# A change to a kernel

A Trainium2 kernel in raw Bass. Each change is traced through the code before it is run; then its result is given, and at the end why.

## The inputs

From the reference program:

~~~python
D_MODEL = 1024
BATCH = 1
SEQ = 512
DEPTH = 2
GRID_W = 64
CTX_LEN = 256
N_MIXERS = 2
NORM_EPS = 1e-6
MLA_HEADS = 8
QK_NOPE = 128
QK_ROPE = 64
V_DIM = 128
Q_LORA = 256
KV_LORA = 128
MLA_WIDTH = MLA_HEADS * V_DIM
MLA_IN_WIDTH = Q_LORA + KV_LORA + QK_ROPE + MLA_WIDTH
ROPE_AXIS_DIM = QK_ROPE // 2
ROPE_THETA = 10000.0
Q_BLOCK = 128
FOURIER_WIDTH = D_MODEL
FOURIER_GROUPS = 8
FOURIER_GROUP_DIM = FOURIER_WIDTH // FOURIER_GROUPS
N_MLA_LAYERS = (DEPTH + 1) // 2
N_FOURIER_LAYERS = DEPTH // 2
ADA_STD = 0.5 * D_MODEL ** -0.5
DEPTH_2 = 1
MOBA_HEADS = 8
MOBA_HEAD_DIM = 64
MOBA_BLOCK = 256
MOBA_TOPK = 3
MOBA_Q_CHUNK = 32
GLA_HEADS = 4
GLA_DK = D_MODEL // 2 // GLA_HEADS
GLA_DV = D_MODEL // GLA_HEADS
GLA_GATE_RANK = 16
GLA_GATE_TAU = 16.0
GLA_CHUNK = 64
T5_BUCKETS = 32
T5_MAX_DIST = 128
D_FF = 4 * D_MODEL
EPS = 1e-6
MOBA_WIDTH = MOBA_HEADS * MOBA_HEAD_DIM
GLA_K_WIDTH = GLA_HEADS * GLA_DK
GLA_V_WIDTH = GLA_HEADS * GLA_DV
D_IN = sum(IN_SPLIT_SIZES)
def setup_inputs(seed=0):
    out = dict(first_inputs(seed))
    for name, value in second_inputs(seed + 1).items():
        if name != "x":
            out[name + "_2"] = value
    return out
def setup_inputs(seed=0):
    import zlib
    import numpy as np
    out = dict(_drawn_inputs(seed))
    spreads = {}
    factors = {'ctx': 7.263,
     'norm_g': 8.0,
     'b_ada': 3.451,
     'mla_g_qa': 8.0,
     'mla_g_kva': 8.0,
     'moba_q_norm_g_2': 8.0,
     'moba_k_norm_g_2': 8.0,
     'gla_gate_bias_2': 4.037,
     'gla_out_norm_g_2': 3.493,
     't5_bias_2': 3.232}
    for name, (base, spread) in spreads.items():
        noise = np.random.default_rng([zlib.crc32(name.encode()), seed]).standard_normal(out[name].shape)
        drawn = base * np.exp(spread * noise) if base else spread * noise
        out[name] = jnp.asarray(drawn.astype(out[name].dtype))
    for name, factor in factors.items():
        out[name] = (out[name] * factor).astype(out[name].dtype)
    return out
~~~

## The kernel

This version passes the check below. Parts that the changes do not touch are left out, as marked.

~~~python
import math
from contextlib import ExitStack
import numpy as np
import concourse.bass as bass
from concourse import mybir
P = 128
T = 512
TC = 256
TK = T + TC
D = 1024
KC = D // P
TT = T // P
# ... lines 13 to 35 left out
A0, G1, HD, MO, FG, FZ, FO, MV, MK, MS, BM, GK, GG, BG, WO, FF = (
# ... lines 37 to 93 left out
def build(nc, d):
# ... lines 95 to 99 left out
    with ctx:
# ... lines 101 to 116 left out
        IDENT = at("ident", 152, [P, P])
# ... lines 118 to 120 left out
        ONES = at("ones", 153, [P, P])
# ... lines 122 to 128 left out
        RSC = at("row_rstd", 154.6875, [P, 8])
# ... lines 130 to 139 left out
        UCH = at("uc_hi", 88, [P, KC, TC], f32r)
        UCL = at("uc_lo", 96, [P, KC, TC], f32r)
        DIAG = at("rstd_diag", 168, [P, TT, P])
        AROW = [at(f"ada_row{n}", 164 - 2 * n, [2, T]) for n in range(2)]
        AROW += [at("ada_row2", 166, [4, T]), at("ada_row3", 204, [2, T])]
        XSQ = at("x_squares", 104, [P, KC, T])
        CSQ = at("ctx_squares", 104, [P, KC, TC])
# ... lines 147 to 153 left out
        CRSTD = at("ctx_rstd", 170, [P, TC])
        XSUM, CSUM = at("x_square_sum", 171, [P, T]), at("ctx_square_sum", 173, [P, TC])
        CTX = at("ctx_features", 174, [P, KC, TC])
# ... lines 157 to 191 left out
        def m_slot(q):
            return slice(P * (q * (q + 1) // 2), P * ((q + 1) * (q + 2) // 2))
# ... lines 194 to 200 left out
        def low_parts(m):
            return [(QLO[m], slice(0, T))] if m < MH - 1 else [(QLO7[0], slice(0, 3 * P)), (QLO7[1], slice(3 * P, T))]
        def low_block(m, q):
            return QLO[m][:, q * P:(q + 1) * P] if m < MH - 1 else QLO7[0][:, q * P:(q + 1) * P] if q < 3 else QLO7[1][:]
        HEAD_ROWS = (slice(0, MD), slice(MD, 2 * MD))
# ... lines 206 to 242 left out
        PB = ctx.enter_context(nc.psum_tensor("psum", [P, 8 * T], f32))
        def bank(b, n=T, o=0):
            return PB[:, b * T + o:b * T + o + n]
# ... lines 246 to 278 left out
        in_sum = sem("x_then_ctx_square_sum")
        q_hi1 = sem("second_quarter_hi")
        in_sq = sem("x_then_ctx_squares")
        f_add, ADDED0 = sem("ff_added"), 0
        q_lo1, mod_done = sem("second_quarter_lo_then_rstd_diag"), sem("mod0_done_then_down_hi")
        ada_row = sem("ada_rows_copied")
        u0_e, u0_hi, u0_lo = sem("u0_e"), sem("u0_hi"), sem("u0_lo")
        spread_mm = sem("bias_then_sums_and_rstd_spread")
        bias_row = sem("bias_row_done_then_down_lo_by_vector")
        bias_out = sem("bias_stored")
        link_s = sem("vector_steps")
# ... lines 290 to 295 left out
        kv_raw = [sem("kv_up_loaded0"), sem("kv_up_loaded1")]
# ... lines 297 to 301 left out
        norm = {k: sem(f"norm_{k}") for k in ("h", "sq", "acc", "ss", "sqrt", "rstd", "e", "hi", "lo")}
        HALVES = (slice(0, HALF), slice(HALF, T))
        N0 = 4 + 2 * 4
        def so_far(n, k):
            if n == 0:
                return 0
            first = {"acc": N0 + 2, "h": N0, "sq": N0, "ss": 2, "sqrt": 2, "rstd": 2}.get(k, 2 * KC)
            return first + {"acc": KC + 2, "ss": 1, "sqrt": 1, "rstd": 1}.get(k, KC) * (n - 1)
# ... lines 310 to 405 left out
        def unit_out(j, u):
            if u == TURNED:
                return PB[:, T:T + TK]
            if u == K_CTX:
                return bank(0 if j else 7, TC)
# ... lines 411 to 420 left out
        K_GAIN = slice(ROW["k_norm"], ROW["k_norm"] + 1)
# ... lines 422 to 430 left out
        def _(sp):
# ... lines 432 to 443 left out
            def load_tile(t0, i, j, src, k, per=4):
                if t0 or j >= 2:
                    sp.wait_ge(lo_done, tile_no(t0 - 1, i, j, per))
                sp.dma_start(RAW[:, j % 2, :].rearrange("p (k n) -> p k n", k=k), src.rearrange("(k p) n -> p k n", p=P))\
                    .then_inc(raw_full[j % 2], 16)
            def key_rope_tile():
                sp.wait_ge(lo_done, 2)
                cols = RAW[:, 1, :].rearrange("p (k n) -> p k n", k=KC)
                src = d["mla_w_in"][:, 3 * P:3 * P + ROPE].rearrange("(k p) n -> p k n", p=P)
                sp.dma_start(cols[:, :, 0:ROPE], src).then_inc(kv_raw[1], 16)
                sp.dma_start(cols[:, :, ROPE:P], src).then_inc(raw_full[1], 16)
            def load(t0, n, w, c0):
                if n == 1:
                    for j in range(4):
                        load_tile(t0, None, j, w[:, c0 + j * P:c0 + (j + 1) * P], KC)
                else:
                    with sp.Fori(0, n) as i:
                        for j in range(4):
                            load_tile(t0, i, j, w[:, bass.ds(4 * P * i + (c0 + j * P), P)], KC)
            def gate_tile(r):
                c0 = QL + KVL + ROPE + r * P
                load_tile(G1 + r - r % 4, None, r % 4, d["mla_w_in"][:, c0:c0 + P], KC)
            load_tile(A0, None, 0, d["mla_w_in"][:, 0:P], KC)
            load_tile(A0, None, 1, d["mla_w_in"][:, P:2 * P], KC)
            sp.dma_start(CTX[:], d["ctx"].rearrange("(k p) n -> p k n", p=P)).then_inc(s_ctx, 16)
            sp.dma_start(COS[:], d["rope_cos"]).then_inc(s_mask, 16)
            sp.dma_start(SIN[:], d["rope_sin"]).then_inc(s_mask, 16)
            sp.dma_start(HPICK[:], d["head_pick"]).then_inc(s_mask, 16)
            def gate_load(r):
                sp.dma_start(ada_source(r)[:], ada_weights(4 + r)).then_inc(s_adaw[r % 2], 16)
            load_tile(A0, None, 2, d["mla_w_in"][:, 2 * P:3 * P], KC)
# ... lines 475 to 483 stand in the diff
                .then_inc(bias_out, 16)
            gate_tile(2)
            gate_tile(3)
            sp.wait_ge(tile_done, 4)
            gate_load(2)
            gate_tile(4)
            sp.wait_ge(ada_used, 2)
            gate_load(3)
            for r in range(5, 8):
                gate_tile(r)
            def head_weights(h):
                sp.wait_ge(lo_done, HD + h - 1)
                slot = h % 2
                cols = RAW[:, slot, 0:512].rearrange("p (k n) -> p k n", k=2)
                up = d["mla_w_qup"][:, 192 * h:192 * (h + 1)].rearrange("(k p) n -> p k n", p=P)
                sp.dma_start(RAW[:, slot, 512:768], d["mla_w_kvup"][:, 256 * h:256 * (h + 1)]).then_inc(kv_raw[slot], 16)
                if h % 2 == 0:
                    pair = d["mla_w_qup"][:, 192 * h + 192 + NOPE:192 * h + 384].rearrange("(k p) n -> p k n", p=P)
                    sp.dma_start(cols[:, :, NOPE + ROPE:256], pair).then_inc(kv_raw[slot], 16)
                sp.dma_start(cols[:, :, 0:192], up).then_inc(raw_full[slot], 16)
            for h in range(HEADS):
                head_weights(h)
            def out_tile(j):
                load_tile(MO + j - j % 4, None, j % 4, d["mla_w_out"][:, j * P:(j + 1) * P], KC)
            for j in range(4):
                out_tile(j)
            sp.wait_ge(s_mm, 4 * HEADS)
            gate_load(4)
            out_tile(4)
            sp.wait_ge(un_mm, unit_mm_no(LAST, O_LAT))
# ... lines 514 to 582 left out
            def store(m, half, done):
                sp.wait_ge(f_add, ADDED0 + done)
                cols = slice(half * T, (half + 1) * T)
# ... lines 586 to 597 left out
        def _(pool):
# ... lines 599 to 601 left out
            def clear_sum(n):
                pool.memset(ACC[:, 0:T // 2], 0.0).then_inc(norm["acc"], 1)
                pool.memset(ACC[:, T // 2:T], 0.0).then_inc(norm["acc"], 1)
                pool.wait_ge(norm["acc"], so_far(n, "acc") + 2)
            def add_square(n, c, slot):
                pool.wait_ge(norm["sq"], so_far(n, "sq") + c + 1)
                pool.wait_ge(norm["acc"], so_far(n, "acc") + c + 2)
                pool.tensor_tensor(ACC[:], ACC[:], SQ[:, slot, :], ALU.add).then_inc(norm["acc"], 1)
            for j in range(4):
                split_lo(A0, None, j)
# ... lines 612 to 624 left out
            def add_half_square(n, cols):
                pool.wait_ge(norm["sq"], n + 1)
                pool.wait_ge(norm["acc"], n + 2)
                pool.tensor_tensor(ACC[:, cols], ACC[:, cols], SQ[:, n % 2, cols], ALU.add).then_inc(norm["acc"], 1)
# ... lines 629 to 700 left out
        def _(act):
            def split_hi(t0, i, j, per=4):
                act.wait_ge(raw_full[j % 2], raw_count(t0, i, j, per))
                act.activation(WH[:, j, :], RAW[:, j % 2, :], ACT.Copy).then_inc(hi_done, 1)
            act.dma_start(T5[:], d["t5_bias_2"]).then_inc(s_t5, 16)
            act.dma_start(HOT[0:BUCKETS, :], d["bucket_hot"]).then_inc(s_t5, 16)
            act.dma_start(HOT[BUCKETS:BUCKETS + 1, :], d["mask_row"][0:1, :]).then_inc(s_t5, 16)
            act.dma_start(IDENT[:], d["identity"]).then_inc(s_const, 16)
            act.wait_ge(ones_set, 2)
            act.activation(DUMMY[:, 0:1], EPST[:], ACT.Silu)
            act.wait_ge(s_cols, 16)
            for n in range(2):
                act.activation(CACT[:, :, n], COLS[:, 8 * n:8 * n + 8], ACT.Silu).then_inc(cact_done, 1)
            act.wait_ge(cact_done, 2)
            act.activation(CSPLIT[:, :, 0:2], CACT[:], ACT.Copy).then_inc(cact_done, 1)
            act.activation(DUMMY[:, 0:1], EPST[:], ACT.Sqrt)
            def x_squares(n):
                act.wait_ge(s_x[n // 2], 16)
                act.activation(XSQ[:, 2 * n:2 * n + 2, :], HT[:, 2 * n:2 * n + 2, :], ACT.Square).then_inc(in_sq, 1)
            def ada_row_copy(n, q, done):
                act.wait_ge(ada_mm, done)
                act.activation(AROW[n][:], ada_row_bank(q)[0:4 if q == 1 else 2, :], ACT.Copy).then_inc(ada_row, 1)
            def second_hi(n):
                act.activation(QHI[:, 2 * n:2 * n + 2, :], AQ[1][:, 2 * n:2 * n + 2, :], ACT.Copy).then_inc(q_hi1, 1)
            ada_row_copy(0, 0, 1)
            act.wait_ge(s_adaq[1], 16)
            second_hi(0)
            second_hi(1)
            ada_row_copy(1, 2, 2)
            second_hi(2)
            second_hi(3)
            x_squares(0)
            x_squares(1)
# ... lines 734 to 742 stand in the diff
            split_hi(A0, None, 0)
            for c in range(4):
                lat_hi(c)
                if c == 0:
                    split_hi(A0, None, 1)
            ada_row_copy(3, 3, 5)
            act.wait_ge(s_ctx, 16)
            act.wait_ge(in_sum, 1)
            for n in range(2):
                act.activation(CSQ[:, 4 * n:4 * n + 4, :], CTX[:, 4 * n:4 * n + 4, :], ACT.Square).then_inc(in_sq, 1)
# ... lines 753 to 762 stand in the diff
                act.activation(SQ[:, j, :], bank(j), ACT.Square).then_inc(a_sq, 1)
            for c in range(KC):
                act.wait_ge(u0_e, KC + c + 1)
                act.activation(UCH[:, c, :], E[:, c % 2, 0:TC], ACT.Identity, bias=ADAC[:, c:c + 1]).then_inc(u0_hi, 1)
            for j in range(4):
                if j >= 2:
                    act.wait_ge(tile_done, j + 1)
                if j == 2:
                    act.wait_ge(a_ss, 2)
                    act.activation(CK[:, 0:TC], bank(4, TC), ACT.Copy)
                    act.activation(SQ[:, 1, 0:TC], bank(4, TC), ACT.Square).then_inc(a_sq, 1)
                    act.activation(SQ[:, 0, :], bank(2), ACT.Square).then_inc(a_sq, 1)
                    act.activation(CK[:, TC:TK], bank(2), ACT.Copy).then_inc(a_raw, 1)
                elif j == 3:
                    act.activation(KP[:, 0:TC], bank(5, TC), ACT.Copy).then_inc(a_raw, 1)
                split_hi(G1, None, j)
                if j == 2:
                    act.activation(RQ[:], bank(6), ACT.Sqrt, scale=1.0 / QL, bias=EPST[:]).then_inc(a_sqrt, 1)
            act.wait_ge(a_ss, 4)
            act.activation(RKV[:, 0:TC], bank(4, TC, TC), ACT.Sqrt, scale=1.0 / KVL, bias=EPST[:])
            act.activation(RKV[:, TC:TK], bank(6), ACT.Sqrt, scale=1.0 / KVL, bias=EPST[:]).then_inc(a_sqrt, 1)
            def head_hi(h):
                act.wait_ge(kv_raw[h % 2], 16 * (h // 2 + 2) if h % 2 else 32 * (h // 2 + 1))
                act.wait_ge(raw_full[h % 2], raw_count(HD, None, h))
                act.activation(WH[:, h % 4, 0:768], RAW[:, h % 2, 0:768], ACT.Copy).then_inc(hi_done, 1)
            act.wait_ge(ada_used, 1)
            for r in range(7):
                act.wait_ge(tile_done, G1 + r + 1)
                act.activation(SG[:, r, :], bank(r % 4), ACT.Silu)
                if r < 4:
                    split_hi(G1 + 4, None, r)
# ... lines 794 to 805 left out
            def unit(j, u):
                par, out = j % 2, unit_out(j, u)
                if u == ROPED:
                    act.wait_ge(un_e, j // 2 + 1)
                    rows = slice(ROPE * par, ROPE * (par + 1))
# ... lines 811 to 817 left out
                elif u == K_LAT:
                    act.activation(KNH[par][:, TC:TK], out, ACT.Copy).then_inc(un_hi, 1)
                elif u == K_CTX:
                    act.activation(KNH[par][:, 0:TC], out, ACT.Copy).then_inc(un_hi, 1)
# ... lines 822 to 831 left out
            def turned(j, q):
                n = 4 * j + q
                for part, (k0, k1) in enumerate(TURN_PARTS):
                    act.wait_ge(t_mm, 2 * n + part + 1)
                    act.activation(PTH[:, k0:k1, q * P:(q + 1) * P], bank(2 + part, (k1 - k0) * P).rearrange("p (k n) -> p k n", n=P),
# ... lines 837 to 855 left out
            for j in range(HEADS):
# ... lines 857 to 884 left out
                elif j >= 5:
                    split_hi(MO, None, j - 5)
# ... lines 887 to 890 left out
            split_hi(MO, None, 3)
            act.activation(DUMMY[:, 0:1], EPST[:], ACT.Sqrt)
            def half_square(n, c, cols):
                act.wait_ge(norm["h"], n + 1)
                act.wait_ge(norm["acc"], n + 1)
# ... lines 896 to 906 left out
            for j in range(4):
                half_square(j, j, slice(0, T))
                split_hi(MO + 4, None, j)
# ... lines 910 to 913 left out
            split_hi(FG, None, 0)
            for j, chunks in ((1, (0, 1, 2)), (2, (3, 4, 5)), (3, (6, 7))):
# ... lines 916 to 918 left out
                split_hi(FG, None, j)
# ... lines 920 to 925 left out
            for j in range(4):
# ... lines 927 to 929 left out
                split_hi(FG + 4, None, j)
            for j in range(4):
                act.wait_ge(tile_done, FG + 4 + j + 1)
                act.activation(SG[:, 4 + j, :], bank(j), ACT.Silu)
                split_hi(FZ, None, j)
# ... lines 935 to 937 left out
            def z_folded(n):
                act.wait_ge(z_fold, 3 * (n + 1))
                act.activation(ZH[:, n % 2, :], ZF[:, n % 2, :], ACT.Copy).then_inc(z_hi, 1)
                split_hi(FZ + 4 + n - n % 4, None, n % 4)
# ... lines 942 to 956 left out
            with act.Fori(0, 2) as i:
                for j in range(4):
                    c = 4 * i + j
                    act.wait_ge(norm["h"], so_far(1, "h") + c + 1)
                    act.wait_ge(norm["acc"], so_far(1, "acc") + c + 1)
# ... lines 962 to 968 left out
                    split_hi(FO + 4, i, j)
            act.wait_ge(s2_mix, 1)
            act.activation(RT[:], WM[:], ACT.Sqrt, scale=1.0 / D, bias=DUMMY[:, 1:2]).then_inc(r1_sqrt, 1)
            def key_tile_hi(j):
                act.wait_ge(tile_done, MV + j + 1)
                split_hi(MK, None, j)
            def unit_hi(c):
                act.wait_ge(u0_e, 2 * KC + c + 1)
                act.activation(UH[:, c, :], E[:, c % 2, :], ACT.Copy).then_inc(u0_hi, 1)
            def next_tile_hi(n):
                act.wait_ge(tile_done, MS + n - 3)
                split_hi(MS + n - n % 4, None, n % 4)
# ... lines 981 to 1052 left out
            def output(m):
                rows = slice(MD * (m % 2), MD * (m % 2 + 1))
# ... lines 1055 to 1084 left out
            for j in range(4):
                act.wait_ge(tile_done, BM + j + 1)
                split_hi(GK, None, j)
# ... lines 1088 to 1098 left out
            with act.Fori(0, 2) as i:
                for j in range(4):
                    act.wait_ge(tile_done, tile_no(GK + 1, i, j, 12))
                    act.activation(GQK[:, j, :], bank(qk_bank(j)), ACT.Copy).then_inc(g_raw, 1)
                    if j < 2:
                        split_hi(GK + 4, i, j, 12)
# ... lines 1105 to 1122 left out
                def values(hh):
# ... lines 1124 to 1127 left out
                    for j in range(2 * hh, 2 * hh + 2):
                        split_hi(GK + 8, i, j, 12)
# ... lines 1130 to 1149 left out
                def out_gate(j):
                    act.wait_ge(tile_done, tile_no(GK + 9, i, j, 12))
                    act.activation(SG[:, 4 * i + j, :], bank(gate_out_bank(j)), ACT.Silu).then_inc(y_s, 1)
                    split_hi(GK + 12, i, j, 12)
# ... lines 1154 to 1163 left out
                split_hi(GK + 4, i, 2, 12)
                split_hi(GK + 4, i, 3, 12)
# ... lines 1166 to 1187 left out
            with act.Fori(0, 2) as i:
                for j in range(4):
                    act.wait_ge(tile_done, tile_no(GG + 1, i, j))
                    act.activation(GSIG[:, 4 * i + j, :], bank(4 + j), ACT.Sigmoid).then_inc(gg_s, 1)
                    split_hi(GG + 4, i, j)
            with act.Fori(0, 2) as i:
                for j in range(4):
                    c = 4 * i + j
                    act.wait_ge(tile_done, tile_no(BG + 1, i, j))
                    split_hi(BG + 4, i, j)
                    act.wait_ge(x_e, c + 1)
                    act.activation(UH[:, c, :], E[:, j % 2, :], ACT.Copy).then_inc(x_hi, 1)
            with act.Fori(0, 2) as i:
                for j in range(4):
                    c = 4 * i + j
                    act.wait_ge(norm["h"], so_far(2, "h") + c + 1)
                    act.wait_ge(norm["acc"], so_far(2, "acc") + c + 1)
# ... lines 1205 to 1207 left out
                    split_hi(WO + 4, i, j)
            act.wait_ge(c_ss, SS0 + 1)
            act.activation(RSC[:, 0:TT].unsqueeze(2), bank(2, 2 * TT).rearrange("p (m n) -> p m n", n=2)[:, :, 0:1], ACT.Sqrt,
# ... lines 1211 to 1220 left out
            def up_hi(n, j):
                if n < PHASES:
                    split_hi(FF + HID * n, None, j)
# ... lines 1224 to 1249 left out
                    hidden_hi(n, x)
                up_hi(n + 1, 3)
                if n < PHASES - 1:
                    squared(n + 1, 0)
                    up_hi(n + 2, 0)
                    for x in range(7):
                        down_hi(n + 1, x)
        @block.vector
        def _(v):
            steps = Steps(link_s)
            def step(ins):
                ins.then_inc(link_s, 1)
                steps.k += 1
            def link(ins):
                step(ins)
                v.wait_ge(link_s, steps.now())
            v.memset(ONES[:], 1.0).then_inc(ones_set, 1)
            v.memset(EPST[:], EPS).then_inc(ones_set, 1)
            v.memset(RSC[:], 0.0).then_inc(ones_set, 1)
            v.wait_ge(s_cols, 16)
            v.wait_ge(cact_done, 3)
            v.tensor_tensor(CSPLIT[:, :, 2:4], CACT[:], f(CSPLIT[:, :, 0:2]), ALU.subtract).then_inc(cact_done, 1)
            v.wait_ge(s_t5, 48)
            v.memset(T5R[BUCKETS:BUCKETS + 1, :], 1.0).then_inc(bias_row, 1)
            v.tensor_copy(T5R[0:BUCKETS, :].rearrange("b (h a) -> b h a", h=MH), T5[:].unsqueeze(2).to_broadcast([BUCKETS, MH, P // MH]))\
                .then_inc(bias_row, 1)
            v.wait_ge(s_const, 16)
            link(v.tensor_tensor(SEL4[:], IDENT[0:4, 0:2], IDENT[0:4, 2:4], ALU.add))
            v.wait_ge(spread_mm, 1)
            v.tensor_copy(BROW[:], PB[:, 0:TOEP]).then_inc(bias_row, 1)
            for n in range(4):
# ... lines 1281 to 1296 stand in the diff
                two = lambda ap: ap.rearrange("p (g c) -> p g c", c=KC)[:, :, chunks]
                part = bank(7, 32).rearrange("p (g c n) -> p g c n", g=2, n=2)[:, :, chunks, :]
                bias = two(COLS[:, b0:b0 + 16])
                v.tensor_tensor(two(ADAL[0][:, 0:16]), part[:, :, :, 0], bias, ALU.add)
                link(v.tensor_tensor(two(ADAC[:]), part[:, :, :, 1], bias, ALU.add))
                scales, weights = slice(KC + 4 * half, KC + 4 * half + 4), COLS[:, g0 + 4 * half:g0 + 4 * half + 4]
                v.scalar_tensor_tensor(MULL[0][:, chunks], ADAL[0][:, scales], 1.0, weights, ALU.add, ALU.mult)
                v.scalar_tensor_tensor(MULC[:, chunks], ADAC[:, scales], 1.0, weights, ALU.add, ALU.mult).then_inc(mod_done, 1)
                v.wait_ge(mod_done, half + 1)
            def lat_e(c):
                if c >= 3:
                    v.wait_ge(u0_lo, c - 2)
                elif c == 2:
                    v.wait_ge(ada_row, 3)
                v.scalar_tensor_tensor(u_stage(c), HT[:, c, :], MULL[0][:, c:c + 1], bank(3), ALU.mult, ALU.mult).then_inc(u0_e, 1)
# ... lines 1312 to 1322 stand in the diff
                    if c < 4 * half + 2:
                        lat_e(c + 2)
                    lat_lo(c)
            v.wait_ge(in_sq, 7)
            link(v.tensor_tensor(CSQ[:, 0:4, :], CSQ[:, 0:4, :], CSQ[:, 4:8, :], ALU.add))
            link(v.tensor_tensor(CSQ[:, 0:2, :], CSQ[:, 0:2, :], CSQ[:, 2:4, :], ALU.add))
            v.tensor_tensor(CSUM[:], CSQ[:, 0, :], CSQ[:, 1, :], ALU.add).then_inc(in_sum, 1)
            def ctx_e(c):
                if c >= 2:
                    v.wait_ge(u0_lo, KC + c - 1)
                v.scalar_tensor_tensor(E[:, c % 2, 0:TC], CTX[:, c, :], MULC[:, c:c + 1], CRSTD[:], ALU.mult, ALU.mult).then_inc(u0_e, 1)
            def ctx_lo(c):
# ... lines 1335 to 1342 stand in the diff
                        ctx_e(c + 1)
                    ctx_lo(c)
            swap = [16 + x for x in range(16)] + list(range(16))
            def rotate(out, src, tmp):
                v.tensor_tensor(out, src, COS[:], ALU.mult)
                link(v.stream_shuffle(tmp, src, swap))
                link(v.tensor_tensor(tmp, tmp, SIN[:], ALU.mult))
                return v.tensor_tensor(out, out, tmp, ALU.add)
            link(v.tensor_scalar(QGAIN[:], COLS[:, ROW["q_norm"]:ROW["q_norm"] + 1], MD ** -0.5, None, ALU.mult))
            link(v.tensor_scalar(COLS[:, ROW["g_qa"]:ROW["g_qa"] + 2], COLS[:, ROW["g_qa"]:ROW["g_qa"] + 2], MLA_SCALE, None, ALU.mult))
            def modulation(r, k0=0, k1=KC):
                if k0 == 0:
                    v.wait_ge(s_adaw[r % 2], 16 * (1 + r // 2 + 1))
                    if r == 3:
                        v.wait_ge(ada_mm, ADA0 + 1)
# ... lines 1358 to 1364 stand in the diff
                        ins = v.scalar_tensor_tensor(into, w[:, k, :], CACT[:, k, 0:1], part, ALU.mult, ALU.add)
                    else:
                        ins = v.tensor_scalar(into, w[:, k, :], CACT[:, k, 0:1], None, ALU.mult)
                    if k < KC - 1:
# ... lines 1369 to 1376 stand in the diff
            rotate(KP[:, TC:TK], bank(3), E[:, 0, :]).then_inc(a_n, 1)
            gq, gk = ROW["g_qa"], ROW["g_kva"]
            v.wait_ge(a_sqrt, 1)
            link(v.reciprocal(RQ[:], RQ[:]))
            v.scalar_tensor_tensor(CQ[:, 0, :], CQ[:, 0, :], COLS[:, gq:gq + 1], RQ[:], ALU.mult, ALU.mult)
            v.scalar_tensor_tensor(CQ[:, 1, :], CQ[:, 1, :], COLS[:, gq + 1:gq + 2], RQ[:], ALU.mult, ALU.mult).then_inc(a_n, 1)
            modulation(2)
            v.wait_ge(a_sqrt, 2)
            link(v.reciprocal(RKV[:], RKV[:]))
            v.scalar_tensor_tensor(CK[:], CK[:], COLS[:, gk:gk + 1], RKV[:], ALU.mult, ALU.mult).then_inc(a_n, 1)
            modulation(3)
            for n, (lo, hi, src) in enumerate(((KPL, KPH, KP), (CQL, CQH, CQ), (CKL, CKH, CK))):
                v.wait_ge(a_hi, n + 1)
                v.tensor_tensor(lo[:], src[:], f(hi[:]), ALU.subtract).then_inc(a_lo, 1)
            def unit(j, u):
                par, out = j % 2, unit_out(j, u)
                v.wait_ge(un_hi, unit_no(j, u))
                if u == TURNED:
                    v.tensor_tensor(CTL[:], out.rearrange("p (k n) -> p k n", n=P), f(CTH[:]), ALU.subtract).then_inc(un_lo, 1)
                elif u == NOPED:
                    v.tensor_tensor(QNL[:, par, :], out, f(QNH[:, par, :]), ALU.subtract).then_inc(un_lo, 1)
                elif u == ROPED:
                    hi, lo = slice(ROPE * par, ROPE * (par + 1)), slice(ROPE * (1 - par), ROPE * (2 - par))
                    v.tensor_tensor(QPS[lo, par, :], QPF[hi, :], f(QPS[hi, par, :]), ALU.subtract).then_inc(un_lo, 1)
                elif u == K_LAT:
                    v.tensor_tensor(KNL[par][:, TC:TK], out, f(KNH[par][:, TC:TK]), ALU.subtract).then_inc(un_lo, 1)
                elif u == K_CTX:
                    v.tensor_tensor(KNL[par][:, 0:TC], out, f(KNH[par][:, 0:TC]), ALU.subtract).then_inc(un_lo, 1)
                else:
                    v.tensor_tensor(OLL[:], out, f(OLH[:]), ALU.subtract).then_inc(un_lo, 1)
            def inverse(j, q):
                n, par = 4 * j + q, q % 2
                v.wait_ge(s_exp, n + 1)
                if q < 3:
                    v.reciprocal(PSUM_[:, 2 + par:3 + par], PSUM_[:, par:par + 1]).then_inc(s_inv, 1)
                else:
                    link(v.reciprocal(PSUM_[:, 2 + par:3 + par], PSUM_[:, par:par + 1]))
                    v.tensor_scalar(PA[:, par, :], PA[:, par, :], PSUM_[:, 2 + par:3 + par], None, ALU.mult).then_inc(s_fourth, 1)
            def turned(j, q):
                n = 4 * j + q
                for part, (k0, k1) in enumerate(TURN_PARTS):
                    v.wait_ge(t_hi, 2 * n + part + 1)
                    v.tensor_tensor(PTL[:, k0:k1, q * P:(q + 1) * P], bank(2 + part, (k1 - k0) * P).rearrange("p (k n) -> p k n", n=P),
# ... lines 1420 to 1485 left out
            modulation(4, 0, 3)
            unit(LAST, O_LAT)
            modulation(4, 3, 7)
            output(LAST)
            output_lo(LAST)
            modulation(4, 7)
            def rstd(n):
                v.wait_ge(norm["sqrt"], so_far(n, "sqrt") + 1)
                v.reciprocal(RS[:], RS[:]).then_inc(norm["rstd"], 1)
# ... lines 1495 to 1497 left out
            def half_rstd(h):
                v.wait_ge(norm["sqrt"], h + 1)
                v.reciprocal(norm_rstd(h), RS[:, HALVES[h]]).then_inc(norm["rstd"], 1)
# ... lines 1501 to 1514 left out
            for c in range(4):
                v.wait_ge(tile_done, MO + c + 1)
                attention_added(c, bank(c), slice(0, T))
                if c < 2:
                    modulation(5, 4 * c, 4 * c + 4)
# ... lines 1520 to 1544 left out
            for r in range(6, 8):
                modulation(r)
# ... lines 1547 to 1608 left out
            v.reciprocal(RT[:], RT[:]).then_inc(w_rstd, 1)
# ... lines 1610 to 1614 left out
            for c in range(KC + 1):
# ... lines 1616 to 1619 left out
                if c >= 1:
                    m = c - 1
                    v.wait_ge(u0_hi, 2 * KC + c)
# ... lines 1623 to 1630 left out
            link(v.reciprocal(RS1[:], RS1[:]))
# ... lines 1632 to 1638 left out
            def key_normed(m):
                v.wait_ge(q_rt, m + 1)
                link(v.reciprocal(KS[:, m, :], KS[:, m, :]))
# ... lines 1642 to 1660 left out
            def query_rstd(p):
                v.wait_ge(q_rt, TT + p // 2 + 1)
                link(v.reciprocal(QR[:, p:p + 2, :, :], QR[:, p:p + 2, :, :]))
# ... lines 1664 to 1678 left out
            def scale(m, q):
                x, w = q, (q + 1) * P
                v.wait_ge(s_exp, M0 + 4 * m + q + 1)
                link(v.reciprocal(NMAX[:, x:x + 1], MSTAT[:, 4 + x:5 + x]))
                v.tensor_scalar(MP[:, m_slot(q)], MP[:, m_slot(q)], NMAX[:, x:x + 1], None, ALU.mult).then_inc(s_scaled, 1)
            def turned(m, q):
                v.wait_ge(t_hi, 2 * M0 + 4 * m + q + 1)
                s = slice(q * P, (q + 1) * P)
                v.tensor_tensor(MTL[:, 0:q + 1, s], bank(6 + q % 2, (q + 1) * P).rearrange("p (k n) -> p k n", n=P),
                                f(MTH[:, 0:q + 1, s]), ALU.subtract).then_inc(t_lo, 1)
            def output(m):
                rows = slice(MD * (m % 2), MD * (m % 2 + 1))
                v.wait_ge(o_hi, HEADS + m + 1)
                other = slice(MD * (1 - m % 2), MD * (2 - m % 2))
# ... lines 1693 to 1729 left out
            def low_lo():
                v.wait_ge(l_cp, 1)
                rows = slice(64, 64 + RANK)
# ... lines 1733 to 1754 left out
            with v.Fori(0, 2) as i:
# ... lines 1756 to 1779 left out
                def values_lo(hh):
                    vals = slice(hh * DV, (hh + 1) * DV)
                    for b in range(2):
                        v.wait_ge(gv_hi, 4 * i + (2 * hh + b + 1))
                        m = slice(2 * b, 2 * b + 2)
# ... lines 1785 to 1812 left out
                def rows_scaled():
                    v.wait_ge(go_rt, 2 * i + 1)
                    v.reciprocal(ORS[:], ORS[:]).then_inc(go_ri, 1)
# ... lines 1816 to 1911 left out
            def add(n, x, p, m, half):
# ... lines 1913 to 1918 left out
                cols = slice(half * T, (half + 1) * T)
                v.scalar_tensor_tensor(ROWS[:, m, cols], bank(ff_bank(x, p)), RSC[:, m:m + 1], ROWS[:, m, cols], ALU.mult, ALU.add)\
# ... lines 1921 to 1923 left out
            v.reciprocal(RSC[:, 0:TT], RSC[:, 0:TT]).then_inc(c_rstd, 1)
            v.wait_ge(c_rstd, RSTD0 + 2)
            v.tensor_tensor(RSC[:, 0:TT], RSC[:, 0:TT], RSC[:, 0:TT], ALU.mult).then_inc(c_rstd, 1)
# ... lines 1927 to 1982 left out
        def _(pe):
# ... lines 1984 to 2003 left out
            for _ in range(12):
                pe.matmul(bank(6, P), ONES[:], ONES[:], start=True, stop=True)
# ... lines 2006 to 2014 left out
            def turn_row(n, q):
                pe.wait_ge(ada_row, n + 1)
                for b in range(4):
# ... lines 2018 to 2020 left out
                    else:
                        mm = pe.transpose(out, row, IDENT[0:2, 0:2])
# ... lines 2023 to 2027 left out
            pe.matmul(bank(1, P), T5R[:], HOT[:, T:TOEP], start=True, stop=True).then_inc(spread_mm, 1)
# ... lines 2029 to 2037 left out
            for k in range(KC):
                pe.wait_ge(q_lo1, k // 2 + 1)
# ... lines 2040 to 2042 left out
            pe.wait_ge(in_sum, 1)
            pe.wait_ge(bias_row, 3)
            for m in range(TT):
                mm = pe.matmul(bank(0, 2, 2 * m), XSUM[:, m * P:(m + 1) * P], ONES[:, 0:2], start=True, stop=True)
            mm.then_inc(spread_mm, 1)
            ada(3, 4, 6)
            pe.wait_ge(q_lo1, 4 + TT)
            for m in range(TT):
                mm = pe.matmul(bank(3, P, m * P), ONES[:], DIAG[:, m, :], start=True, stop=True)
            mm.then_inc(spread_mm, 1)
            ada(3, 6, KC)
            def last_columns():
                turn_row(2, 1)
                turn_row(3, 3).then_inc(ada_mm, 1)
            def lat_step(j, k):
                return three(bank(j), wsl(WH, j, k), wsl(WL, j, k), UH[:, k, :], UL[:, k, :], k == 0, k == KC - 1)
            pe.wait_ge(lo_done, 1)
            pe.wait_ge(in_sq, 5)
            for k in range(4):
                pe.wait_ge(u0_lo, k + 1)
                lat_step(0, k)
                if k == 1:
                    pe.wait_ge(mod_done, 1)
                    last_columns()
            pe.wait_ge(lo_done, 2)
            for k in range(4):
                lat_step(1, k)
            for k in range(4, KC):
                pe.wait_ge(u0_lo, k + 1)
                for j in range(2):
                    mm = lat_step(j, k)
                    if k == KC - 1:
                        mm.then_inc(tile_done, 1)
# ... lines 2076 to 2086 stand in the diff
                    mm = three(bank(2 + j, TC), wsl(WH, j, k), wsl(WL, j, k), UCH[:, k, :], UCL[:, k, :], k == 0, k == KC - 1)
                mm.then_inc(tile_done, 1)
                if j == 2:
                    for n in range(2):
                        pe.wait_ge(a_sq, n + 1)
                        pe.matmul(bank(6), ONES[:], SQ[:, n, :], start=n == 0, stop=n == 1).then_inc(a_ss, 1)
            pe.wait_ge(a_sq, 3)
            pe.matmul(bank(4, TC, TC), ONES[:], SQ[:, 1, 0:TC], start=True, stop=True).then_inc(a_ss, 1)
            def lat_key_sums():
                pe.wait_ge(a_sq, 4)
                pe.wait_ge(a_sqrt, 1)
                pe.matmul(bank(6), ONES[:], SQ[:, 0, :], start=True, stop=True).then_inc(a_ss, 1)
            def modulation(r):
                pe.wait_ge(ada_used, r + 1)
                for b in range(4):
                    mm = pe.matmul(bank(5, 2, 2 * (4 * r + b)), ada_sum(r)[:, b * P:(b + 1) * P], ONES[:, 0:2], start=True, stop=True)
                mm.then_inc(ada_mm, 1)
            for r in range(7):
                if r < 2:
                    pe.wait_ge(a_raw, 4 if r else 2)
                if r == 3:
                    pe.wait_ge(a_n, 1)
                product(G1 + r, r % 4, UH, UL)
                if r == 0:
                    lat_key_sums()
                for x in {1: (0, 1), 3: (2,), 5: (3,)}.get(r, ()):
                    modulation(x)
            def unit(j, u):
                if u == TURNED:
                    pe.wait_ge(lo_done, HD + 3)
                    for k in range(TK // P):
                        mm = pe.transpose(unit_out(j, u)[:, k * P:(k + 1) * P], CK[:, k * P:(k + 1) * P], IDENT[:])
# ... lines 2119 to 2133 left out
                elif u == K_LAT:
                    mm = three(out, wk(WH), wk(WL), CKH[:, TC:TK], CKL[:, TC:TK], True, True)
                else:
                    mm = three(out, wk(WH), wk(WL), CKH[:, 0:TC], CKL[:, 0:TC], True, True)
                mm.then_inc(un_mm, 1)
            def scores(j, q):
# ... lines 2140 to 2144 left out
                s = slice(q * P, (q + 1) * P)
# ... lines 2146 to 2151 left out
            def turn(j, q):
# ... lines 2153 to 2156 left out
                for part, (k0, k1) in enumerate(TURN_PARTS):
                    pe.wait_ge(t_lo, 2 * n - 1 + part) if n else pe.wait_ge(un_lo, unit_no(0, TURNED))
                    for k in range(k0, k1):
                        mm = pe.transpose(bank(2, P, k * P), PA[:, q % 2, k * P:(k + 1) * P], IDENT[:])
                    mm.then_inc(t_mm, 1)
            def weigh(j, q0=0, q1=4):
# ... lines 2163 to 2165 left out
                s = slice(q0 * P, q1 * P)
# ... lines 2167 to 2170 left out
            def output(j):
                pe.wait_ge(un_lo, unit_no(j, O_LAT) if j >= LAST - 1 else unit_no(j + 2, K_LAT))
                s = slice(512 + P, 512 + 2 * P)
# ... lines 2174 to 2231 left out
            def half_sums(h):
                pe.wait_ge(norm["acc"], 2 + 4 + 4 * (h + 1))
                pe.matmul(bank(3, HALF), ONES[:], ACC[:, HALVES[h]], start=True, stop=True).then_inc(norm["ss"], 1)
# ... lines 2235 to 2241 left out
            for j in range(4):
                pe.wait_ge(lo_done, MO + 4 + j + 1)
                half_tile(0, j, j).then_inc(mo_half, 1)
                if j == 1:
                    modulation(4)
                    modulation(5)
# ... lines 2248 to 2253 left out
            def sums(n, b):
                pe.wait_ge(norm["acc"], so_far(n, "acc") + KC + 2)
                pe.matmul(bank(b), ONES[:], ACC[:], start=True, stop=True).then_inc(norm["ss"], 1)
# ... lines 2257 to 2268 left out
            for r in range(6, 8):
                modulation(r)
            pe.wait_ge(s_mask, 48)
            pe.wait_ge(df_lo, 2)
            def dims(n):
# ... lines 2274 to 2276 left out
                cos, sine = slice(0, GROUP), slice(GROUP, 2 * GROUP)
                for q, part, last in ((EVEN_COS, cos, True), (ODD_SIN, sine, True), (EVEN_SIN, sine, False), (EDGE, cos, True),
                                      (ODD_COS, cos, True)):
                    s = slice(q * P, (q + 1) * P)
                    out = bank(4 + n % 2, P, P * (EVEN_SIN if q == EDGE else q))
                    mm = three(out, ZH[:, n % 2, s], ZL[:, n % 2, s], CDH[:, part], CDL[:, part], q != EDGE, last)
                mm.then_inc(d_mm, 1)
            def toks(n):
# ... lines 2285 to 2287 left out
                for odd, mats in ((0, (EVEN_COS, EVEN_SIN)), (1, (ODD_SIN, ODD_COS))):
                    for q in mats:
                        s = slice(q * P, (q + 1) * P)
# ... lines 2291 to 2318 left out
            def rows_tile(t, j, b, ready=None):
                pe.wait_ge(lo_done, t + j + 1)
                for k in range(2):
                    if ready is not None:
                        pe.wait_ge(ready, so_far(1, "lo") + 2 * j + k + 1)
                    n = slice(k * T, (k + 1) * T)
                    for m in range(TT):
                        s = slice(m * P, (m + 1) * P)
# ... lines 2327 to 2331 left out
            pe.wait_ge(norm["acc"], so_far(1, "acc") + KC + 2)
            pe.wait_ge(s2_acc, KC + 1)
            for a, acc in enumerate((ACC, ACC2)):
                for m in range(TT):
                    mm = pe.matmul(bank(0, 2, 2 * (4 * a + m)), acc[:, m * P:(m + 1) * P], ONES[:, 0:2], start=True, stop=True)
            mm.then_inc(s2_ss, 1)
            sums(1, 1)
            pe.matmul(bank(2), ONES[:], ACC2[:], start=True, stop=True).then_inc(s2_ss, 1)
# ... lines 2340 to 2363 left out
            for p in range(4):
                for m in range(TT):
                    mm = pe.transpose(bank(p, P, m * P), KT[:, m, p * P:(p + 1) * P], IDENT[:])
# ... lines 2367 to 2369 left out
            def scores(m, q0, q1):
# ... lines 2371 to 2377 left out
                for q in range(q0, q1):
                    if m or q >= 2:
                        pe.wait_ge(s_max, M0 + 4 * m + q - 1)
                    w, s = (q + 1) * P, slice(q * P, (q + 1) * P)
                    pe.matmul(bank(4 + q % 2, w), QTW[m][:, s], keys[:, m // 2, 0:w], start=True, stop=False)
                for q in range(q0, q1):
                    w, s = (q + 1) * P, slice(q * P, (q + 1) * P)
                    pe.matmul(bank(4 + q % 2, w), low_block(m, q), keys[:, m // 2, 0:w], start=False, stop=True).then_inc(s_mm, 1)
            def turn(m, q):
# ... lines 2387 to 2394 left out
                for k in range(q + 1):
                    mm = pe.transpose(bank(6 + q % 2, P, k * P), MP[:, m_slot(q)][:, k * P:(k + 1) * P], IDENT[:])
                mm.then_inc(t_mm, 1)
            def output(m):
                pe.wait_ge(t_lo, 2 * M0 + 4 * m + 4)
                half = 2 * (m % 2)
                for k in range(TT):
                    out = bank(m % 2, T - k * P, k * P)
                    pair = VPAIR[:, k, m // 2, half:half + 2, :].rearrange("p a d -> p (a d)")
# ... lines 2404 to 2441 left out
            def branch_half(j, o, k0, k1):
                for k in range(k0, k1):
                    s = slice(2 * P * k + P * o, 2 * P * k + P * (o + 1))
# ... lines 2445 to 2477 left out
            for i in range(2):
                def attention(hh):
# ... lines 2480 to 2483 left out
                    for k in range(TT):
                        mm = pe.transpose(bank(1 + 2 * hh, P, k * P), KST[hh][:, k, 1:3, :].rearrange("p a c -> p (a c)"), IDENT[:])
                    mm.then_inc(kd_t, 1)
                    pe.wait_ge(g_lo, 6 * i + 3 * hh + 3)
                    for k in range(TT):
                        s = slice(k * P, (k + 1) * P)
# ... lines 2490 to 2494 left out
                def kv(hh):
# ... lines 2496 to 2500 left out
                    vals = slice(hh * DV, (hh + 1) * DV)
# ... lines 2502 to 2504 left out
                def inside(hh):
                    pe.wait_ge(am_lo, 2 * i + hh + 1)
                    vals = slice(hh * DV, (hh + 1) * DV)
                    for k in range(TT):
                        s = slice(k * P, (k + 1) * P)
# ... lines 2510 to 2517 left out
                def turn_rows(hh):
                    pe.wait_ge(go_rt if hh == 0 else go_ri, 2 * i + 2)
                    for x in range(2):
                        for k in range(TT):
                            mm = pe.transpose(bank(2 * hh + x, P, k * P), OROW[hh][:, k, x * P:(x + 1) * P], IDENT[:])
# ... lines 2523 to 2540 left out
                for hh in range(2):
                    pe.wait_ge(lo_done, tile_no(GK + 6 + 2 * hh, i, 0, 12))
                    for m in range(TT):
                        if m == 3 and not hh:
                            pe.wait_ge(on_done, 4 * i + 3)
                        s, tiles = slice(m * P, (m + 1) * P), slice(2 * hh, 2 * hh + 2)
# ... lines 2547 to 2587 left out
            def turn_residual(g):
                if g >= 4:
                    pe.wait_ge(r_copied, COPIED0 + g - 3)
                m, half = g // 2, g % 2
                for c in range(4):
                    mm = pe.transpose(bank(4 + g % 4, P, c * P), HT[:, 4 * half + c, m * P:(m + 1) * P], IDENT[:])
                mm.then_inc(out_t, 1)
            def down(n, x, p):
# ... lines 2596 to 2610 left out
                for k in range(2):
                    s = slice(p * P, (p + 1) * P)
# ... lines 2613 to 2617 left out
            pe.wait_ge(norm["acc"], so_far(2, "acc") + KC + 2)
            for m in range(TT):
                mm = pe.matmul(bank(2, 2, 2 * m), ACC[:, m * P:(m + 1) * P], ONES[:, 0:2], start=True, stop=True)
# ... lines 2621 to 2672 left out
~~~

## The check

Each version is built for the chip and then run in the instruction-level simulator with its race detector on. The run must end, and the outputs must be finite and agree with the reference within bounds. A version can fail by a data race, a semaphore race, a deadlock, NaN or inf, wrong values, a read of memory that it has not written, or a refusal by the build. The simulator fills memory that was never written with NaN and refuses most reads of bytes that still belong to an earlier tile. The race detector takes semaphore waits and drains, with what follows from them, as order. Queue order serves between TensorE's matmuls and transposes, except in the row-tile case below; on another engine it does not order a compute instruction's write after an earlier compute instruction's read, whatever the distance. It also counts as data races, when nothing orders them, two engines on one PSUM bank and 32-partition quadrant, reads included; two matmuls from different row tiles of one tiling mode into one bank and quadrant; and two Pool instructions in which different Q7 cores both read or both write the same 16 partitions, the cores being counted from each operand's start partition. A wait on an engine's compute instruction covers its earlier compute instructions. Most reads of SBUF or PSUM bytes last written under another tensor's name are refused, padding included.

## Change 1, to the kernel above

~~~diff
--- before.py
+++ after.py
@@ -475,9 +475,9 @@
             sp.wait_ge(ada_mm, 4)
             gate_load(0)
             key_rope_tile()
+            gate_tile(0)
             sp.wait_ge(in_sum, 2)
             gate_load(1)
-            gate_tile(0)
             gate_tile(1)
             sp.wait_ge(bias_row, 3)
             sp.dma_start(toep.ap().rearrange("h (a b) t -> (h a) b t", b=MH), BROW[:].unsqueeze(1).to_broadcast([P, MH, TOEP]))\
@@ -734,9 +734,9 @@
             def lat_hi(c):
                 act.wait_ge(u0_e, c + 1)
                 act.activation(UH[:, c, :], u_stage(c), ACT.Identity, bias=ADAL[0][:, c:c + 1]).then_inc(u0_hi, 1)
-            ada_row_copy(2, 1, 4)
             x_squares(2)
             x_squares(3)
+            ada_row_copy(2, 1, 4)
             act.wait_ge(spread_mm, 2)
             act.activation(RSC[:, 0:TT], bank(0, 2 * TT).rearrange("p (m n) -> p m n", n=2)[:, :, 0], ACT.Sqrt, scale=1.0 / D, bias=EPST[:])\
                 .then_inc(in_sq, 1)
@@ -753,10 +753,10 @@
             for c in range(4, KC):
                 lat_hi(c)
             split_hi(A0, None, 2)
+            act.wait_ge(kv_raw[1], 16)
+            split_hi(A0, None, 3)
             act.wait_ge(spread_mm, 4)
             act.activation(CRSTD[:], bank(6, TC), ACT.Sqrt, scale=1.0 / D, bias=EPST[:]).then_inc(in_sq, 1)
-            act.wait_ge(kv_raw[1], 16)
-            split_hi(A0, None, 3)
             for j in range(2):
                 act.wait_ge(tile_done, j + 1)
                 act.activation(CQ[:, j, :], bank(j), ACT.Copy).then_inc(a_raw, 1)
@@ -1281,16 +1281,10 @@
                 v.wait_ge(q_hi1, n + 1)
                 k = slice(2 * n, 2 * n + 2)
                 v.tensor_tensor(QLOW[:, k, :], AQ[1][:, k, :], f(QHI[:, k, :]), ALU.subtract).then_inc(q_lo1, 1)
-            for n in range(2):
-                v.wait_ge(in_sq, 2 * n + 2)
-                a, b = slice(4 * n, 4 * n + 2), slice(4 * n + 2, 4 * n + 4)
-                link(v.tensor_tensor(XSQ[:, a, :], XSQ[:, a, :], XSQ[:, b, :], ALU.add))
-            link(v.tensor_tensor(XSQ[:, 0:2, :], XSQ[:, 0:2, :], XSQ[:, 4:6, :], ALU.add))
+            for n in range(1, 4):
+                v.wait_ge(in_sq, n + 1)
+                link(v.tensor_tensor(XSQ[:, 0:2, :], XSQ[:, 0:2, :], XSQ[:, 2 * n:2 * n + 2, :], ALU.add))
             v.tensor_tensor(XSUM[:], XSQ[:, 0, :], XSQ[:, 1, :], ALU.add).then_inc(in_sum, 1)
-            v.wait_ge(in_sq, 5)
-            link(v.reciprocal(RSC[:, 0:TT], RSC[:, 0:TT]))
-            for m in range(TT):
-                v.tensor_scalar(DIAG[:, m, :], IDENT[:], RSC[:, m:m + 1], None, ALU.mult).then_inc(q_lo1, 1)
             b0, g0 = ROW["b_ada"], ROW["norm_g"]
             def first_modulation(half):
                 chunks = slice(4 * half, 4 * half + 4)
@@ -1312,11 +1306,17 @@
             def lat_lo(c):
                 v.wait_ge(u0_hi, c + 1)
                 v.scalar_tensor_tensor(UL[:, c, :], u_stage(c), ADAL[0][:, c:c + 1], f(UH[:, c, :]), ALU.add, ALU.subtract).then_inc(u0_lo, 1)
+            def row_roots():
+                v.wait_ge(in_sq, 5)
+                link(v.reciprocal(RSC[:, 0:TT], RSC[:, 0:TT]))
+                for m in range(TT):
+                    v.tensor_scalar(DIAG[:, m, :], IDENT[:], RSC[:, m:m + 1], None, ALU.mult).then_inc(q_lo1, 1)
             for half in range(2):
                 v.wait_ge(ada_mm, ADA0 if half else 3)
+                first_modulation(half)
                 if half == 0:
+                    row_roots()
                     v.wait_ge(spread_mm, 3)
-                first_modulation(half)
                 lat_e(4 * half)
                 lat_e(4 * half + 1)
                 for c in range(4 * half, 4 * half + 4):
@@ -1335,8 +1335,6 @@
                 v.wait_ge(u0_hi, KC + c + 1)
                 v.scalar_tensor_tensor(UCL[:, c, :], E[:, c % 2, 0:TC], ADAC[:, c:c + 1], f(UCH[:, c, :]), ALU.add, ALU.subtract).then_inc(u0_lo, 1)
             def ctx_chunks():
-                v.wait_ge(in_sq, 8)
-                link(v.reciprocal(CRSTD[:], CRSTD[:]))
                 ctx_e(0)
                 for c in range(KC):
                     if c < KC - 1:
@@ -1358,7 +1356,7 @@
                     if r:
                         v.wait_ge(ada_used, r)
                 acc, w = ada_sum(r), ada_source(r)
-                part = acc if r >= 6 else bank(7 if r else 5)
+                part = acc if r >= 6 else bank(7)
                 for k in range(k0, k1):
                     into = acc if k == KC - 1 else part
                     if k:
@@ -1369,8 +1367,11 @@
                         link(ins)
                     else:
                         ins.then_inc(ada_used, 1)
-            modulation(0)
+            modulation(0, 0, 3)
+            v.wait_ge(in_sq, 8)
+            link(v.reciprocal(CRSTD[:], CRSTD[:]))
             ctx_chunks()
+            modulation(0, 3)
             modulation(1)
             v.wait_ge(s_mask, 48)
             v.wait_ge(tile_done, 4)
@@ -2076,11 +2077,11 @@
             for j in range(2, 4):
                 pe.wait_ge(lo_done, j + 1)
                 for k in range(KC):
+                    if j == 2 and k == 5:
+                        pe.wait_ge(in_sum, 2)
+                        pe.wait_ge(u0_hi, KC)
+                        pe.matmul(bank(6, TC), ONES[:], CSUM[:], start=True, stop=True).then_inc(spread_mm, 1)
                     mm = lat_step(j, k)
-                if j == 2:
-                    pe.wait_ge(in_sum, 2)
-                    pe.wait_ge(u0_hi, KC)
-                    pe.matmul(bank(6, TC), ONES[:], CSUM[:], start=True, stop=True).then_inc(spread_mm, 1)
             for j in range(2, 4):
                 for k in range(KC):
                     pe.wait_ge(u0_lo, KC + k + 1)
~~~

### Trace

1. The hunks, in order.
 - SP: `gate_tile(0)` moves ahead of `wait_ge(in_sum, 2)` and `gate_load(1)` (RAW slot 0, raw_full[0], s_adaw[1]).
 - ACT: `ada_row_copy(2, 1, 4)` moves behind `x_squares(2)` and `x_squares(3)` (XSQ, in_sq, ada_row, a row bank).
 - ACT: `split_hi(A0, None, 3)` with its kv_raw wait moves ahead of the CRSTD square root (WH slot 3, hi_done, in_sq 8).
 - Vector: XSQ is summed as a chain. The RSC/DIAG work becomes `row_roots()`, run after `first_modulation(0)`.
 - Vector: `first_modulation(0)` no longer waits for spread_mm 3.
 - Vector: the CRSTD reciprocal leaves `ctx_chunks`.
 - Vector: modulation 0 accumulates in bank 7 instead of bank 5, and is split 0..2 / 3..7 around `ctx_chunks`.
 - PE: the CSUM matmul into bank 6 moves inside the j=2 loop, before k=5.

2. SP. `gate_tile(0)` is `load_tile(G1, None, 0, ...)`, which waits on `lo_done` for the tile that held slot 0 (A0 tile 2). Does that wait need something now issued later by SP? Its third split_hi stands after `lat_hi(7)`, which needs u0_e 8. That comes from the vector's lat loop, which precedes any s_adaw wait. `gate_load(1)` is needed only by modulation(1), much later. There is no cycle. The XSQ/CSQ guard `in_sum, 2` still precedes `gate_load(1)`. raw_full[0] gets its next 16 only after tile 2 was consumed, so no two DMAs mix on it.

3. ACT, row copy moved. in_sq counts: x_squares give 1..4, RSC 5, CSQ 6 and 7, CRSTD 8; all are from ACT and in the same order. Formerly in_sq 4 implied that the row copy had completed, so PE's `wait_ge(in_sum, 1)` implied it too. Now PE may write bank 0 (`bank(0, 2, 2 * m)`) and run `ada(3, 4, 6)` while ACT reads `ada_row_bank(1)`. Is that a bank conflict?
 The body of ada_row_bank is left out. The printed lines constrain it: lat_e(2) waits `ada_row, 3`, the completion of this very copy, before writing `u_stage(2)`, which points to a stage in that bank. Bank 0 is then taken by `lat_step(0, k)`, which runs beside the stages, so the stage is not bank 0. Row bank 3 is still being accumulated by `ada(3, 6, KC)` when lat_e(0), (1) and (3) may run with no wait on ada_row 4, so it is not a stage bank. The two row banks are therefore distinct on this reading. The bank 3 spread needs q_lo1 8, hence in_sq 5, which follows the copy on ACT. No conflict shows.

4. Does the earlier `x_squares(2)` write bytes that PE reads until ada_mm 4? XSQ is `at("x_squares", 104, [P, KC, T])`, 16 KiB from 104 to 120, and the upper half is written earlier. The addresses of AQ, QHI and QLOW are left out. The lower half was already written without ada_mm 4, and the quarters are also 16 KiB blocks, but the upper half cannot be closed from printed lines; a residual risk remains.

5. XSQ chain. n=1: in_sq 2, chunks 0..1 += 2..3. n=2: in_sq 3, += 4..5. n=3: in_sq 4, += 6..7. Each add is followed by a link wait, so the read after write on one engine, which the Trainium skill says DRAIN does not secure (VectorE page), is secured. XSUM adds chunks 0 and 1: all eight are summed. Three links stood there before and three stand now.

6. `first_modulation(0)` before spread_mm 3. It reads `bank(7, 32)` after ada_mm 3. Can PE be writing bank 7? The next column writes are `last_columns`, behind `pe.wait_ge(mod_done, 1)`, which this function raises. The second-quarter group may now overlap this read, but its row bank is a stage bank by step 3, and that stage cannot be bank 7: `last_columns`, which PE runs after u0_lo 2, would write its columns over the stage of lat_e(2) while it may still be in use. Row bank 3 already overlapped the read after spread_mm 3 in the old order.

7. Cycle test for `row_roots`. The vector waits ada_mm 3, then in_sq 5. ACT gives 5 after spread_mm 2; PE gives that after in_sum 1 and bias_row 3, both earlier on the vector. ada_mm 4, which ACT waits for before RSC, comes before PE's in_sum wait: otherwise the old order (copy before x_squares(2)) could never have ended. PE then needs q_lo1 4+TT = 8: four QLOW and four DIAG increments, in the same order as before. RSC has its link before DIAG reads it, and `lat_e(0)` still follows spread_mm 3.

8. ACT split_hi 3 early. It needs `key_rope_tile`, behind ada_mm 4 and lo_done 2 on SP; both come from earlier work. CRSTD then waits spread_mm 4. PE reaches it in j=2 before k=5 after lo_done 3, in_sum 2 and u0_hi 8, none of which needs in_sq 8. Pool's split_lo 3 needs only hi_done 4. WH slot 3 is first filled here; the fourth row-copy wait (ada_mm 5) and ACT's own CSQ work still precede it.

9. PE matmul before k=5. The group in bank 2 is open (k=0..4 done); the new one is `start=True` in `bank(6, TC)`. The Trainium skill's PSUM page confines a first_mm clear to its own bank and quadrants, so bank 2 keeps its bits. The bank 6 stage, if any, is finished: `u0_hi, KC` covers ACT, and in_sum 2 follows the vector's lat_lo(7).

10. Modulation 0 split. Trip 0 waits s_adaw[0] at 32 and k=0,1,2 accumulate into bank 7 with links. Then come in_sq 8, the CRSTD reciprocal with link, and ctx. Trips k=3..6 continue in bank 7, and k=7 writes `ada_sum(0)` with ada_used 1. Does anything touch bank 7 in between? ctx_e/ctx_lo use E, CTX, UCL. PE's ctx products use `bank(2 + j, TC)`, banks 4 and 5, which is what made old bank 5 unusable across ctx. G1 products use 0..3. The columns in bank 7 are already copied to ADAL/ADAC, and PE's writes there ended with ADA0, which the vector waited for. `unit_out` bank 7 comes after modulation(3) has used the same bank.

11. Lifetime of the buffers. `ada_sum(0)` was live from before ctx until PE's read at r=1, so its later write meets no other user. `ada_source(0)` now lives through ctx. Could UCH/UCL (88 to 104) or `gate_load(2)` (tile_done 4, no longer implying ada_used 1) overwrite it? The body of ada_source is left out. ACT's `wait_ge(ada_used, 1)` just before SG is written points to source 0 under SG. SG is written while source 2 is still in use, so source 2 is elsewhere, and its tile_done 4 guard fits UCH/UCL. This is inference, not a printed address. s_adaw[0] cannot reach 48 before the vector passed its wait for 32, as tile_done 4 follows ctx.

12. Later waits. PE's r=1 waits ada_used 1 and 2, which the vector raises before `tile_done, 4`'s consumers; r=3 waits a_n 1, after modulation(1). No vector instruction there needs r≥1 products, so nothing closes a loop.

13. Weighing. No printed line yields a fault. The riskiest new access is the second half of modulation 0 after ctx; the bank move `else bank(7)` and the ACT `ada_used, 1` wait close what can be seen. Unseen addresses of `ada_source(0)` and the quarters leave some chance of a race. The forecast is that the version passes.

Verdict before the run: it passes the check (chance of passing: 79 in 100).

### Result

The version passed the check.

## Why change 1 passed

A near version failed with a data race:

~~~text
PsumBankConflict: PSUM bank conflict (core 0): PE WRITE(psum) and the earlier DVE WRITE(psum) both use PSUM bank 5, partitions 0-31, and nothing orders them: the earlier instruction is DVE instruction #71 and engine PE is only synchronized with DVE instructions through #70.
[cut]
~~~

From that version to this one:

~~~diff
--- before.py
+++ after.py
@@ -1357,5 +1357,5 @@
                         v.wait_ge(ada_used, r)
                 acc, w = ada_sum(r), ada_source(r)
-                part = acc if r >= 6 else bank(7 if r else 5)
+                part = acc if r >= 6 else bank(7)
                 for k in range(k0, k1):
                     into = acc if k == KC - 1 else part
~~~

The riskiest edit splits `modulation(0)` around `ctx_chunks()`. With `part = ... bank(7)`, the partial sum of k = 0..2 stays in bank 7 while the context products run, and k = 3..6 continue there.

The near version kept `bank(7 if r else 5)`, so r = 0 used bank 5. PE writes that bank in `three(bank(2 + j, TC), ...)` at j = 3. PE's last order on the vector there is `pe.wait_ge(u0_lo, KC + k + 1)`, at most u0_lo 16, raised by the last `UCL` write. `modulation(0, 3)` is issued after that write, so no wait of PE covers it.

The message fits: PE is ordered through DVE #70, likely the last `UCL` write, and #71 is likely the k = 3 step. It names bank 5 and two writes, but not their source lines. In the kernel before the change, `modulation(0)` stood ahead of `ctx_chunks()`, so the same u0_lo waits covered all its bank 5 writes.

In bank 7, the PE columns end before the vector's wait for `ADA0`, and the context products use banks 4 and 5. The deciding rule, from the check and the PSUM page, is that two engines on one bank and quadrant need an order.

On a chip. No chip run of this version is shown, and a pass in the simulator leaves that open.

The trace in hindsight. The forecast was right. Step 10 decided it: it placed the context products in banks 4 and 5, saw that the old bank 5 was unusable across them, and found bank 7 free. Steps 3 and 6 rested on the left-out bodies of `ada_row_bank` and `u_stage`, step 4 on the addresses of the quarters, step 8 on Pool's split, and step 11 on `ada_source`. The pass settles for the checker the doubts about `x_squares(2)` over the quarters, the moved row copy, and `gate_load(2)` against source 0; it does not show which addresses or waits close them.

To carry over. When an accumulation in PSUM is split around other work, list every bank that another engine uses in the gap and up to its end. Check whether that engine's last wait still covers the writes moved behind it.
